# A change to a kernel

A Trainium2 kernel in raw Bass. Each change is traced through the code before it is run; then its result is given, and at the end why.

## The inputs

From the reference program:

~~~python
D_MODEL = 1024
BATCH = 1
SEQ = 2048
DEPTH = 1
GDN_HEADS = 4
GDN_DK = 128
GDN_DV = 128
CONV_K = 4
CHUNK = 64
ATTN_HEADS = 8
ATTN_DH = 64
DILATED_PAIRS = ((128, 1), (512, 4), (2048, 16))
QBLK = 128
NUM_BUCKETS = 32
REL_MAX_DIST = 2048
N_GROUPS = 4
EXPERTS_PER_GROUP = 8
N_EXPERTS = N_GROUPS * EXPERTS_PER_GROUP
TOP_K = 2
D_EXPERT = 256
MOE_BLK = 128
EPS = 1e-6
NEG_INF = -1e30
GDN_QK_W = GDN_HEADS * GDN_DK
GDN_V_W = GDN_HEADS * GDN_DV
ATTN_W = ATTN_HEADS * ATTN_DH
MIX_W = GDN_V_W + ATTN_W
GDN_CONV_W = 2 * GDN_QK_W + GDN_V_W
IN_COLS = GDN_CONV_W + GDN_V_W + 2 * GDN_HEADS + 3 * ATTN_W
kernel_name = "hybrid_gdn_dilated_attn_hmoe_block"
_drawn_inputs = setup_inputs
def setup_inputs(seed: int = 0) -> dict:
    key = jax.random.key(seed)
    ks = jax.random.split(key, 22)
    f32 = jnp.float32
    D = D_MODEL
    def nrm(k, shape, scale):
        return jax.random.normal(k, shape, f32) * scale
    dt = jnp.exp(jax.random.uniform(ks[8], (DEPTH, GDN_HEADS), f32, math.log(1e-3), math.log(1e-1)))
    return {
        "x": nrm(ks[0], (BATCH, SEQ, D), 1.0),
        "c": nrm(ks[1], (BATCH, D), 1.0),
        "w_ada": nrm(ks[2], (DEPTH, D, 6 * D), 0.5 * D ** -0.5),
        "b_ada": nrm(ks[3], (DEPTH, 6 * D), 0.02),
        "norm_mix": 1.0 + nrm(ks[4], (DEPTH, D), 0.02),
        "w_in": nrm(ks[5], (DEPTH, D, IN_COLS), D ** -0.5),
        "w_conv": nrm(ks[6], (DEPTH, CONV_K, GDN_CONV_W), CONV_K ** -0.5),
        "a_log": jnp.log(jax.random.uniform(ks[7], (DEPTH, GDN_HEADS), f32, 1.0, 16.0)),
        "dt_bias": dt + jnp.log(-jnp.expm1(-dt)),
        "gdn_norm": 1.0 + nrm(ks[9], (DEPTH, GDN_DV), 0.02),
        "attn_norm": 1.0 + nrm(ks[10], (DEPTH, ATTN_W), 0.02),
        "w_out": nrm(ks[11], (DEPTH, MIX_W, D), MIX_W ** -0.5),
        "rel_bias": nrm(ks[12], (NUM_BUCKETS, ATTN_HEADS), 0.5),
        "norm_ffn": 1.0 + nrm(ks[13], (DEPTH, D), 0.02),
        "w_router_group": nrm(ks[14], (DEPTH, D, N_GROUPS), D ** -0.5),
        "w_router_expert": nrm(ks[15], (DEPTH, D, N_EXPERTS), D ** -0.5),
        "w_gate": nrm(ks[16], (DEPTH, N_EXPERTS, D, D_EXPERT), D ** -0.5),
        "w_up": nrm(ks[17], (DEPTH, N_EXPERTS, D, D_EXPERT), D ** -0.5),
        "w_down": nrm(ks[18], (DEPTH, N_EXPERTS, D_EXPERT, D), D_EXPERT ** -0.5),
        "norm_final": 1.0 + nrm(ks[19], (D,), 0.02),
    }
def setup_inputs(seed=0):
    import zlib
    import numpy as np
    out = dict(_drawn_inputs(seed))
    spreads = {}
    factors = {'norm_mix': 3.374,
     'gdn_norm': 4.375,
     'attn_norm': 3.958,
     'norm_ffn': 2.683,
     'norm_final': 2.801}
    for name, (base, spread) in spreads.items():
        noise = np.random.default_rng([zlib.crc32(name.encode()), seed]).standard_normal(out[name].shape)
        drawn = base * np.exp(spread * noise) if base else spread * noise
        out[name] = __import__('jax').numpy.asarray(drawn.astype(out[name].dtype))
    for name, factor in factors.items():
        out[name] = (out[name] * factor).astype(out[name].dtype)
    return out
~~~

## The kernel

This version passes the check below. Parts that the changes do not touch are left out, as marked.

~~~python
import concourse.bass as bass
from concourse import mybir
from contextlib import ExitStack, contextmanager
F32 = mybir.dt.float32
I32 = mybir.dt.int32
U32 = mybir.dt.uint32
ALU = mybir.AluOpType
ACT = mybir.ActivationFunctionType
AX = mybir.AxisListType
P = 128
T = 2048
NT = T // P
D = 1024
KD = D // P
EPS = 1e-6
NEG = -1e30
BANK = 512
GH = 4
GW = GH * P
CONV = 4
NCONV = 3 * GH
AH = 8
# ... lines 23 to 27 left out
NE = 32
# ... lines 29 to 47 left out
NWB = 4
# ... lines 49 to 77 left out
class Chain:
# ... lines 79 to 85 left out
    def loop(self, times, per):
        start, self.n = self.base + self.n, 0
        with self.eng.Fori(0, times) as i:
            self.base = i * per + start
            yield i
            assert self.n == per, (self.n, per)
        self.base, self.n = start + times * per, 0
class Signal:
    def __init__(self, sem, step, credit):
        self.inc, self.step, self.credit = (sem, step), step, credit
    def n(self, n):
        return self.inc[0], n * self.step + self.credit * self.step
class Room:
    def __init__(self, nc, tag):
        self.nc, self.tag, self.ctx, self.all, self.sem_list = nc, tag, ExitStack(), [], []
# ... lines 101 to 108 left out
        return self.ctx.enter_context(self.nc.sbuf_tensor(f"{self.tag}_{name}", shape, dt))
    def plain(self, name):
        self.sem_list.append(self.nc.alloc_semaphore(name=f"{self.tag}_{name}"))
        return self.sem_list[-1]
    def sig(self, name, step=1, credit=1):
        s = Signal(self.plain(name), step, credit)
        self.all.append(s)
        return s
    def sigs(self, name, n=2, step=1, credit=1):
        return [self.sig(f"{name}{k}", step, credit) for k in range(n)]
    def block(self):
        for s in self.all:
            self.nc.sync.sem_inc(s.inc[0], s.step * s.credit)
# ... lines 122 to 130 left out
def condition_and_project(nc, m, a):
    HALVES = 2
    KH = KD // HALVES
    NW, NX = 3, 3
    BLOCKS = 6 * D // BANK
    FIRST = 2 * D // BANK
    THIRD = NTOK // 3
    ZB = GW - THIRD
    VB = THIRD - ZB
    ROW_A, ROW_B, ROW_C, ROW_M = 4, 5, 6, 7
    with Room(nc, "cp") as R:
# ... lines 142 to 154 left out
        ps = m.ps
        S = R.sigs
        c_in, cst_in, wt_in, nrm_in = R.sig("c_in", 16), R.sig("cst_in", 16), R.sig("wt_in", 16), R.sig("nrm_in", 16)
        w_in, bb_in, x_in = S("w_in", NW, 16), S("bb_in", 2, 16), S("x_in", NX, 16)
# ... lines 159 to 164 left out
        with R.block() as block:
            @block.sync
            def _(sp):
# ... lines 168 to 172 left out
                def load_bias(n):
                    if n >= 2:
                        sp.wait_ge(*mod_ready.n(n - 1))
                    sp.dma_start(bb[:, n % 2, :], row_bc(a["b_ada"], BANK, n * BANK)).then_inc(*bb_in[n % 2].inc)
                def load_x(t):
                    if t >= NX:
                        sp.wait_ge(*xg_ready.n(t - NX + 1))
                    sp.dma_start(x[:, t % NX, :], a["x"][t]).then_inc(*x_in[t % NX].inc)
# ... lines 181 to 221 left out
            def _(pe):
# ... lines 223 to 237 left out
                pe.wait_ge(*wt_in.n(KD // 2))
                for t in range(NT):
# ... lines 240 to 244 left out
                    for g, (read, done) in enumerate(((za_ready, a_done), (vb_ready, b_done), (ba_ready, c_done))):
# ... lines 246 to 248 left out
                        last.then_inc(*done.inc)
                over_partitions(BLOCKS - 1)
            @block.scalar
            def _(act):
                link = Chain(act, act_self)
                def squares(t):
                    b = t % NX
                    act.wait_ge(*x_in[b].n(t // NX + 1))
                    if t >= NX:
                        act.wait_ge(*xg_ready.n(t - NX + 1))
                    link(nc.scalar.activation(junk[:, :], x[:, b, :], ACT.Square, accum_out=ss[:, b:b + 1]))
                    nc.scalar.activation(ss[:, b:b + 1], ss[:, b:b + 1], ACT.Sqrt, bias=eps[:, :], scale=1.0 / D).then_inc(*std_ready.inc)
                def take_ht(t):
                    b = t % 2
                    act.wait_ge(*tr_done.n(t + 1))
                    nc.scalar.copy(m.ht[:, :, t * P:(t + 1) * P], ps[:, 2 * b:2 * b + 2, :].rearrange("p a (k n) -> p (a k) n", n=P)).then_inc(*ht_ready.inc)
# ... lines 265 to 268 left out
                for t in range(NT):
# ... lines 270 to 278 left out
                    nc.scalar.activation(z[:, b, THIRD:GW], ps[:, ROW_B, 0:ZB], ACT.Silu).then_inc(*zb_ready.inc)
                    act.wait_ge(*v_out[b].n(t // 2))
                    nc.scalar.copy(v[:, b, 0:VB], ps[:, ROW_B, ZB:THIRD]).then_inc(*vb_ready.inc)
            @block.vector
            def _(dve):
                link = Chain(dve, dve_self)
                V = nc.vector
                def weigh(n):
                    blk, half = n // HALVES, n % HALVES
                    to = acc[:, blk % 2, :]
                    dve.wait_ge(*w_in[n % NW].n(n // NW + 1))
                    if half == 0 and blk >= 2:
                        dve.wait_ge(*sum_done.n(blk - 1))
                    for k in range(KH):
                        by = ct[:, half * KH + k:half * KH + k + 1]
                        if half == 0 and k == 0:
                            ins = V.tensor_scalar(to, w[:, n % NW, k, :], by, None, ALU.mult)
                        else:
                            ins = V.scalar_tensor_tensor(to, w[:, n % NW, k, :], by, to, ALU.mult, ALU.add)
                        if k < KH - 1:
                            link(ins)
                    ins.then_inc(*w_used.inc)
                    dve.wait_ge(*w_used.n(n + 1))
                    if half == HALVES - 1:
                        dve.sem_inc(*acc_ready.inc)
# ... lines 304 to 349 left out
def project_channels(nc, m, a):
# ... lines 351 to 355 left out
    with Room(nc, "pc") as R:
# ... lines 357 to 377 left out
        early = qkv[0:AH, :, :, :].rearrange("p b c n -> p (b c n)")
# ... lines 379 to 381 left out
        ps = m.ps
        ROWS, KKQ, KT, VT, NTB = 2, 3, 5, 6, 7
        SUM, LAST = 5, 6
        S = R.sigs
        small_in, zeroed = R.sig("small_in", 16), R.sig("zeroed")
        y_ready, sp_ready, g_ready, sums_done, diff_ready, eg_ready, nbe_ready = (R.sig(n) for n in ("y_ready", "sp_ready", "g_ready", "sums_done", "diff_ready", "eg_ready", "nbe_ready"))
# ... lines 388 to 398 left out
        last = ps[:, LAST, 0:NT * GH]
# ... lines 400 to 414 left out
        with R.block() as block:
# ... lines 416 to 603 left out
            def _(act):
# ... lines 605 to 629 left out
                def squares(c):
                    for n, (bank, first, done, ready) in enumerate(((KT, GH, kt_done, ksq_ready), (NTB, 0, qt_done, qsq_ready))):
                        act.wait_ge(*done.n(c + 1))
                        act.wait_ge(*ready.n(c))
                        for h in range(GH):
                            ins = nc.scalar.activation(junk[:, n, hs(h)], ps[:, bank, hs(h)], ACT.Square, accum_out=m.ssq[:, c, first + h:first + h + 1])
                        ins.then_inc(*ready.inc)
# ... lines 637 to 671 left out
            def _(dve):
# ... lines 673 to 703 left out
                def differences(c):
                    b = c % 2
                    dve.wait_ge(*rows_done.n(c + 1))
                    if c >= 2:
                        dve.wait_ge(*n_ready.n(c - 1))
                        dve.wait_ge(*aqk_ready.n(c - 1))
                    dve.wait_ge(*aqk_out[b].n(c // 2))
                    for h in range(GH):
                        V.scalar_tensor_tensor(d1[:, b, hs(h)], ps[:, ROWS, hs(h)], tab(m.gsum, c, h), m.cst[:, C_PS:C_PS + P], ALU.subtract, ALU.add)
                        ins = V.scalar_tensor_tensor(d2[:, b, hs(h)], ps[:, ROWS, hs(h)], tab(m.gsum, c, h), m.cst[:, C_NI:C_NI + P], ALU.subtract, ALU.add)
                    ins.then_inc(*dd_ready.inc)
# ... lines 715 to 775 left out
def deltanet(nc, m, a):
    with Room(nc, "gd") as R:
# ... lines 778 to 788 left out
        ps = m.ps
        Y, ZZ, ZT, KS, U, DS, O = 0, 1, 2, 3, 4, 5, 6
        S = R.sigs
# ... lines 792 to 1049 left out
def attention(nc, m, a):
# ... lines 1051 to 1059 left out
    def units(eng):
        prev = None
        for run in RUNS:
            times, types = run[2], run[3]
# ... lines 1064 to 1079 left out
    def place(unit):
        (_, branch, _, _, first), i, j = unit
        return branch, BR[branch][0], first(i, j)
    with Room(nc, "at") as R:
# ... lines 1084 to 1092 left out
        ps = m.ps
# ... lines 1094 to 1098 left out
        with R.block() as block:
            @block.sync
            def _(sp):
                for unit, prev in units(sp):
# ... lines 1103 to 1112 left out
                    if not unit:
                        for b in range(2):
                            sp.wait_ge(*out[b].n(UNITS // 2 - 1))
                            sp.dma_start(m.my[:, b, 0:GW], m.y_d[b]).then_inc(*tile_in.inc)
# ... lines 1117 to 1128 left out
            def _(pool):
                for unit, prev in units(pool):
                    if unit:
                        b, n, n2 = numbers(unit)
                        lo = first_key(unit)
# ... lines 1134 to 1136 left out
                        nc.gpsimd.tensor_copy(kb[:, b, :, lo:], qk[:, STEPS:, bass.DynSlice(first - (P - lo) * dil, 2 * P - lo, step=dil)]).then_inc(*k_ready[b].inc)
            @block.tensor
            def _(pe):
                def scores(unit, s):
                    b, n, n2 = numbers(unit)
                    lo = first_key(unit)
# ... lines 1143 to 1186 left out
            def _(dve):
                for unit, prev in units(dve):
                    if unit:
                        b, n, n2 = numbers(unit)
                        lo = first_key(unit)
                        for s in range(STEPS):
# ... lines 1193 to 1195 left out
                            nc.vector.scalar_tensor_tensor(p[:, s, :, lo:], ps[:, 2 * e:2 * e + 2, lo:2 * P], DH ** -0.5, bias[:, unit[0][1], 2 * s:2 * s + 2, lo:], ALU.mult, ALU.add).then_inc(*s_read[e].inc)
                            dve.wait_ge(*s_read[e].n(c + 1))
                            nc.vector.tensor_reduce(low[:, b, 2 * s:2 * s + 2], p[:, s, :, lo:], AX.X, ALU.max, negate=True).then_inc(*max_ready[e].inc)
# ... lines 1199 to 1206 left out
            def _(act):
                def take_pt(unit, s):
# ... lines 1209 to 1212 left out
                    nc.scalar.copy(pt[:, e, :, k:, :], ps[:, 4 + e, :].rearrange("p (h k n) -> p h k n", h=2, k=2)[:, :, k:, :]).then_inc(*pt_ready[e].inc)
# ... lines 1214 to 1218 left out
                for unit, prev in units(act):
                    for s in range(STEPS):
# ... lines 1221 to 1224 left out
                        if unit:
                            b, n, n2 = numbers(unit)
                            e, c, lo = s % 2, n2 + s // 2, first_key(unit)
# ... lines 1228 to 1233 left out
def is_tile(t, n):
    return isinstance(t, int) and t == n
def after(b, q):
    return 1 - b, q + b
def before(b, q):
    return 1 - b, q - 1 + b
def mix_and_route(nc, m, a):
    OW = AW + 2 * AH
    LW = NG + NE
    PAIRS = NT // 2
    BIG = 64.0
    with Room(nc, "mo") as R:
# ... lines 1246 to 1252 left out
        lo = R.sb("lo", [P, 2, AH])
        den = R.sb("den", [P, 2, AH])
        ss = R.sb("ss", [P, 2, 2])
        yt = R.sb("yt", [P, 2, KD, P])
# ... lines 1257 to 1272 left out
        pad, padi, ends, le = R.sb("pad", [P, NE]), R.sb("padi", [P, NE], I32), R.sb("ends", [P, NE]), R.sb("le", [P, NE])
# ... lines 1274 to 1277 left out
        ps = m.ps
        S = R.sigs
        eps_set = R.sig("eps_set")
        tile_in, x_in = S("tile_in", 2, 16), S("x_in", 2, 16)
        diff_ready, exp_ready, sum_ready, sq_ready, y_ready = S("diff_ready"), S("exp_ready"), S("sum_ready"), S("sq_ready"), S("y_ready")
        yt_done, yt_ready, w_done = S("yt_done"), S("yt_ready"), S("w_done")
        x2_ready, xsq_ready, h_ready = S("x2_ready"), S("xsq_ready"), S("h_ready")
# ... lines 1285 to 1290 stand in the diff
        dve_self, act_self = R.plain("dve_self"), R.plain("act_self")
        gate, gain2, shift2 = m.mod[:, 2 * D:3 * D], m.mod[:, 4 * D:5 * D], m.mod[:, 3 * D:4 * D]
        def over(ap, n):
            return ap.unsqueeze(2).to_broadcast([P, ap.shape[1], n])
        def steps(loop):
            for t in range(4):
                yield t, t % 2, t // 2
            with loop(NT // 2 - 3) as i:
                yield i * 2 + 4, 0, i + 2
# ... lines 1300 to 1305 stand in the diff
            return isinstance(t, int) and t < 4
        with R.block() as block:
            @block.sync
            def _(sp):
                def load_y(t, b, q):
                    sp.wait_ge(*yt_done[b].n(q))
                    sp.dma_start(y[:, b, 0:GW], one(m.y_d, t)).then_inc(*tile_in[b].inc)
                    src = m.o_d[:, bass.ds(t, 1), :, :].rearrange("n a p w -> p (n a) w")
                    sp.dma_start(o[:, b, :, :], src).then_inc(*tile_in[b].inc)
                def load_x(t, b, q):
# ... lines 1316 to 1318 left out
                    sp.dma_start(x[:, b, :], one(a["x"], t)).then_inc(*x_in[b].inc)
# ... lines 1320 to 1332 left out
                for e in range(NWB):
                    sp.dma_start(m.big[:, e * WGU:(e + 1) * WGU].rearrange("p (k n) -> p k n", k=KD), a["w_gate_up"][e]).then_inc(*first_in.inc)
                sp.wait_ge(*zero_out.n(2))
                sp.wait_ge(*first_in.n(NWB))
# ... lines 1337 to 1355 left out
            def _(pe):
                def transposes(src, bank, done):
                    for k in range(KD):
                        last = nc.tensor.transpose(ps[:, bank + k // 4, (k % 4) * P:(k % 4 + 1) * P], src[:, k * P:(k + 1) * P], m.ident)
                    last.then_inc(*done.inc)
                def turn_y(b, q):
                    pe.wait_ge(*y_ready[b].n(q + 1))
                    b1, q1 = before(b, q)
                    pe.wait_ge(*yt_ready[b1].n(q1 + 1))
                    transposes(y[:, b, :], 0, yt_done[b])
                def turn_h(b, q):
                    pe.wait_ge(*h_ready[b].n(q + 1))
                    b1, q1 = before(b, q)
                    pe.wait_ge(*lg_ready[b1].n(q1 + 1))
                    transposes(h[:, b, :], 6, ht_done[b])
                def logits(b, q):
                    pe.wait_ge(*ht_ready[b].n(q + 1))
# ... lines 1373 to 1413 stand in the diff
                for n in range(2):
                    nc.tensor.transpose(ps[:, 1 + n, 0:P], lists[:, :, n], m.ident).then_inc(*e_done.inc)
            @block.vector
            def _(dve):
# ... lines 1418 to 1430 stand in the diff
                    link(V.reciprocal(den[:, b, :], den[:, b, :]))
                    link(V.tensor_tensor(wt[:, b, :, :], wt[:, b, :, :], den[:, b, :].unsqueeze(1).to_broadcast([P, NB, AH]), ALU.mult))
                    for n in range(NB):
                        on = o[:, b, n, 0:AW].rearrange("p (h d) -> p h d", h=AH)
                        ins = V.tensor_tensor(on, on, wt[:, b, n, :].unsqueeze(2).to_broadcast([P, AH, DH]), ALU.mult)
# ... lines 1436 to 1451 stand in the diff
                    link(V.scalar_tensor_tensor(h[:, b, :], x[:, b, :], ss[:, b, 1:2], gain2, ALU.mult, ALU.mult))
                    V.tensor_tensor(h[:, b, :], h[:, b, :], shift2, ALU.add).then_inc(*h_ready[b].inc)
# ... lines 1454 to 1459 left out
                def choose(q):
                    dve.wait_ge(*lg_ready[0].n(q + 1))
                    dve.wait_ge(*lg_ready[1].n(q + 1))
                    link(V.tensor_copy(lg[:, :, :].rearrange("p t n -> p (t n)"), m.lg[:, bass.ds(q * (2 * LW), 2 * LW)]))
                    gl = lg[:, :, 0:NG]
                    link(V.tensor_reduce(gm[:, :], gl, AX.X, ALU.max))
                    link(V.tensor_tensor(ex[:, :, 0:NG], gl, over(gm[:, :], NG), ALU.subtract))
                    first_of(gone[:, :, :], gl, gm[:, :], NG)
                    link(V.tensor_scalar(gone[:, :, :], gone[:, :, :], -NEG, NEG, ALU.mult, ALU.add))
                    for t in range(2):
                        ins = V.tensor_tensor(el[:, t, :].rearrange("p (g j) -> p g j", g=NG), lg[:, t, NG:].rearrange("p (g j) -> p g j", g=NG), gone[:, t, :].unsqueeze(2).to_broadcast([P, NG, EG]), ALU.add)
                    link(ins)
                    for n in range(2):
                        link(V.tensor_reduce(mx[:, n, :], el[:, :, :], AX.X, ALU.max))
                        first_of(hot[:, n, :, :], el[:, :, :], mx[:, n, :], NE)
                        if n == 0:
                            link(V.scalar_tensor_tensor(el[:, :, :], hot[:, 0, :, :], 2 * NEG, el[:, :, :], ALU.mult, ALU.add))
                    V.tensor_tensor(both[:, :, :], hot[:, 0, :, :], hot[:, 1, :, :], ALU.add).then_inc(*both_ready.inc)
                    V.tensor_tensor(ex[:, :, NG], mx[:, 1, :], mx[:, 0, :], ALU.subtract).then_inc(*sub_ready.inc)
                def place(q):
                    dve.wait_ge(*chance_ready.n(q + 1))
                    dve.wait_ge(*ranks_ready.n(q + 1))
                    link(V.tensor_tensor(base[:, 1, :], base[:, 0, :], ranks[:, 1, 0, :], ALU.add))
                    link(V.tensor_tensor(base[:, 2, :], base[:, 1, :], ranks[:, 1, 1, :], ALU.add))
                    link(V.tensor_tensor(where[:, :, :], ranks[:, 0, :, :], base[:, 0:2, :], ALU.add))
                    link(V.tensor_copy(base[:, 0, :], base[:, 2, :]))
                    for n in range(2):
                        ins = V.tensor_tensor(at[:, n, :, :], hot[:, n, :, :], where[:, :, :], ALU.mult)
                    link(ins)
                    for n in range(2):
                        ins = V.tensor_reduce(destf[:, n, :], at[:, n, :, :], AX.X, ALU.add)
                    link(ins)
                    dve.wait_ge(*scattered.n(q))
                    link(V.tensor_copy(dest[:, :, :], destf[:, :, :]))
                    link(V.tensor_reduce(gs[:, :], ex[:, :, 0:NG], AX.X, ALU.add))
                    link(V.scalar_tensor_tensor(gs[:, :], ex[:, :, NG], 1.0, gs[:, :], ALU.add, ALU.mult))
                    link(V.reciprocal(slots[:, 0, :, 1], gs[:, :]))
                    link(V.tensor_tensor(slots[:, 1, :, 1], slots[:, 0, :, 1], ex[:, :, NG], ALU.mult))
                    for n in range(2):
                        ins = V.tensor_copy(slots[:, n, :, 0], tok[:, :])
                    link(ins)
                    V.tensor_scalar(tok[:, :], tok[:, :], float(2 * P), None, ALU.add).then_inc(*pos_ready.inc)
                    dve.wait_ge(*pos_ready.n(q + 1))
                iota = m.cst[:, C_IOTA:C_IOTA + NE]
                V.memset(zero[:, :], 0.0).then_inc(*zero_set.inc)
                link(V.tensor_scalar(rev[:, :], iota, -1.0, BIG, ALU.mult, ALU.add))
                link(V.tensor_scalar(base[:, 0, :], iota, float(T), None, ALU.mult))
# ... lines 1507 to 1543 stand in the diff
                link(V.tensor_scalar(padi[:, :], padi[:, :], 7, None, ALU.arith_shift_right))
                link(V.tensor_copy(pad[:, :], padi[:, :]))
                link(V.tensor_tensor_scan(ends[:, :], m.ones[:, 0:NE], pad[:, :], 0.0, ALU.mult, ALU.add))
                number = m.cst[:, C_TOK:C_TOK + 1]
                link(V.tensor_scalar(le[:, :], ends[:, :], number, None, ALU.is_le))
                link(V.tensor_reduce(col[:, 0:1], le[:, :], AX.X, ALU.add))
                V.tensor_scalar(eb[:, :], m.ones, col[:, 0:1], None, ALU.mult).then_inc(*e_ready.inc)
                link(V.tensor_tensor(le[:, :], le[:, :], pad[:, :], ALU.mult))
                link(V.tensor_reduce(col[:, 1:2], le[:, :], AX.X, ALU.add))
                link(V.tensor_tensor(col[:, 1:2], number, col[:, 1:2], ALU.subtract))
                link(V.scalar_tensor_tensor(col[:, 2:3], col[:, 0:1], float(NT), col[:, 1:2], ALU.mult, ALU.add))
                V.tensor_copy(coli[:, :], col[:, 2:3]).then_inc(*row_ready.inc)
                link(V.tensor_copy(m.by_expert[:, NWB:NE], ends[:, 0:NE - NWB]))
                link(V.tensor_scalar(pad[:, 0:1], ends[:, NE - 1:NE], -1.0, None, ALU.add))
                link(V.tensor_copy(padi[:, 0:1], pad[:, 0:1]))
                link(V.tensor_scalar(m.pairs[:, 0:1], padi[:, 0:1], 1, None, ALU.arith_shift_right))
                dve.wait_ge(*e_done.n(1))
                link(V.tensor_scalar(byb[:, :], ps[:, 0, 0:NBLK], float(NE - 1), None, ALU.min))
                link(V.tensor_copy(bybi[:, :], byb[:, :]))
                link(V.tensor_scalar(m.by_block[:, 1, :], bybi[:, :], NWB - 1, None, ALU.bitwise_and))
# ... lines 1564 to 1569 left out
            def _(act):
                link = Chain(act, act_self)
                act.wait_ge(*eps_set.n(1))
# ... lines 1573 to 1584 stand in the diff
                    nc.scalar.copy(yt[:, b, :, :].rearrange("p k n -> p (k n)"), ps[:, 0:2, :].rearrange("p k n -> p (k n)")).then_inc(*yt_ready[b].inc)
                def take_ht(b, q):
                    act.wait_ge(*ht_done[b].n(q + 1))
                    act.wait_ge(*lg_done[b].n(q))
                    nc.scalar.copy(ht[:, b, :, :].rearrange("p k n -> p (k n)"), ps[:, 6:8, :].rearrange("p k n -> p (k n)")).then_inc(*ht_ready[b].inc)
                def take_logits(t, b, q):
                    act.wait_ge(*lg_done[b].n(q + 1))
                    nc.scalar.copy(m.lg[:, bass.ds(t * LW, LW)], ps[:, 6, 0:LW]).then_inc(*lg_ready[b].inc)
                def take_ranks(q):
# ... lines 1594 to 1634 stand in the diff
def experts(nc, m, a):
    with Room(nc, "ex") as R:
        idx, to = R.sb("idx", [P, 2], I32), R.sb("to", [P, 2], I32)
        by = R.sb("by", [P, 2])
        xg = R.sb("xg", [P, 2, D])
        xt = R.sb("xt", [P, 2, KD, P])
        wgu = m.big
        wd = R.sb("wd", [P, NWB * (DE // P) * D])
# ... lines 1643 to 1647 left out
        ps = m.ps
        S = R.sigs
        idx_ready, xg_in, seen = S("idx_ready"), [R.plain("xg_in0"), R.plain("xg_in1")], R.plain("seen")
        zero_set, seen_sp = R.sig("zero_set"), R.plain("seen_sp")
        wgu_in, wd_in = S("wgu_in", NWB, 16), S("wd_in", NWB, 16)
        gu_loaded, d_loaded = R.sig("gu_loaded"), R.sig("d_loaded")
        gu_done, y_done = R.sig("gu_done"), R.sig("y_done")
        xt_done, xt_ready, sg_ready, hid_ready = S("xt_done"), S("xt_ready"), S("sg_ready"), S("hid_ready")
        ht_done, ht_ready, y_ready, out = S("ht_done"), S("ht_ready"), S("y_ready"), [R.plain("out0"), R.plain("out1")]
        added = R.sig("added")
        gate = m.mod[:, 5 * D:6 * D]
        WD = DE // P * D
        def blocks(eng):
            pairs = eng.value_load(m.pairs[0:1, 0:1], min_val=1, max_val=NBLK // 2 - 1)
            yield 0, 0, 0, True, False
            with eng.Fori(0, NBLK // 2 - 1) as i:
                with eng.If(i < pairs):
                    yield i * 2 + 1, 1, i, False, False
                    yield i * 2 + 2, 0, i + 1, False, False
            yield pairs * 2 + 1, 1, pairs, False, True
        with R.block() as block:
            @block.sync
            def _(sp):
                def arrived(b, gu, down):
                    sp.wait_ge(*wgu_in[b].n(gu))
                    sp.sem_inc(*gu_loaded.inc)
                    sp.wait_ge(*wd_in[b].n(down))
                    sp.sem_inc(*d_loaded.inc)
                def load_down(e, b):
                    sp.dma_start(wd[:, b * WD:(b + 1) * WD].rearrange("p (k n) -> p k n", k=DE // P), one(a["w_down"], e)).then_inc(*wd_in[b].inc)
                for b in range(NWB):
                    load_down(b, b)
                for b in range(NWB - 1):
                    arrived(b, 0, 1)
                with sp.Fori(0, NE // NWB - 1) as i:
                    for b in range(NWB):
                        e = NWB * i + (NWB + b)
                        free = sp.value_load(m.by_expert[0:1, bass.ds(e, 1)], min_val=0, max_val=NBLK)
# ... lines 1686 to 1695 stand in the diff
                rows = m.h_d.rearrange("t p n -> (t p) n")
                sums = m.acc_d.rearrange("t p n -> (t p) n")
                def gather(b, q):
# ... lines 1699 to 1704 left out
                def add_y(b, q):
                    pool.wait_ge(out[1 - b], q * 16 + 16)
                    pool.sem_inc(*added.inc)
                    pool.wait_ge(*y_ready[b].n(q + 1))
# ... lines 1709 to 1726 left out
            def _(pe):
# ... lines 1728 to 1744 left out
                def down(b, q, started, half):
# ... lines 1746 to 1748 left out
                    pe.wait_ge(*y_ready[b1].n(q1 + 1))
# ... lines 1750 to 1755 left out
                for t, b, q, head, tail in blocks(pe):
# ... lines 1757 to 1768 left out
                    last.then_inc(*ht_done[b].inc)
# ... lines 1770 to 1773 left out
            def _(act):
                def take_x(t, b, q):
# ... lines 1776 to 1778 left out
                    nc.scalar.copy(xt[:, b, :, :].rearrange("p k n -> p (k n)"), ps[:, 0:2, :].rearrange("p k n -> p (k n)")).then_inc(*xt_ready[b].inc)
                take_x(0, 0, 0)
                for t, b, q, head, tail in blocks(act):
# ... lines 1782 to 1786 left out
                    act.wait_ge(*ht_done[b].n(q + 1))
                    if not is_tile(t, 0) and not is_tile(t, 1):
                        act.wait_ge(*y_done.n(t - 1))
                    nc.scalar.copy(hidt[:, b, :, :].rearrange("p k n -> p (k n)"), ps[:, 4, 0:DE]).then_inc(*ht_ready[b].inc)
            @block.vector
            def _(dve):
                nc.vector.memset(zero[:, :], 0.0).then_inc(*zero_set.inc)
                def take_y(t, b, q):
# ... lines 1795 to 1797 left out
                    nc.vector.scalar_tensor_tensor(y[:, b, :], ps[:, 6:8, :].rearrange("p n w -> p (n w)"), m.slot_gate[:, bass.ds(t, 1)], gate, ALU.mult, ALU.mult).then_inc(*y_ready[b].inc)
# ... lines 1799 to 1802 left out
                for t, b, q, head, tail in blocks(dve):
                    dve.wait_ge(*gu_done.n(t + 1))
                    dve.wait_ge(*sg_ready[b].n(q + 1))
                    dve.wait_ge(*ht_done[b].n(q))
# ... lines 1807 to 1813 left out
def finish(nc, m, a):
    NBUF = 4
    with Room(nc, "fi") as R:
# ... lines 1817 to 1823 left out
        x_in, out = R.sigs("x_in", NBUF, 16), R.sigs("out", NBUF, 16)
        sq_ready, o_ready = R.sig("sq_ready"), R.sig("o_ready")
        dve_self, act_self = R.plain("dve_self"), R.plain("act_self")
        with R.block() as block:
            @block.sync
            def _(sp):
                def load(t):
                    if t >= NBUF:
                        sp.wait_ge(*o_ready.n(t - NBUF + 1))
                    sp.dma_start(x[:, t % NBUF, :], m.acc_d[t]).then_inc(*x_in[t % NBUF].inc)
# ... lines 1834 to 1846 left out
            def _(act):
                link = Chain(act, act_self)
                act.wait_ge(*eps_set.n(1))
                for t in range(NT):
                    b = t % NBUF
                    act.wait_ge(*x_in[b].n(t // NBUF + 1))
# ... lines 1853 to 1855 left out
            def _(dve):
# ... lines 1857 to 1859 left out
                for t in range(NT):
# ... lines 1861 to 1863 left out
                    dve.wait_ge(*x_in[b].n(t // NBUF + 1))
# ... lines 1865 to 1891 left out
        m.ps = ctx.enter_context(nc.psum_tensor("ps", [P, 8, BANK], F32))
        m.ident, m.ones = m.cst[:, C_ID:C_ID + P], m.cst[:, C_ONE:C_ONE + P]
# ... lines 1894 to 1958 left out
~~~

## The check

Each version is built for the chip and then run in the instruction-level simulator with its race detector on. The run must end, and the outputs must be finite and agree with the reference within bounds. A version can fail by a data race, a semaphore race, a deadlock, NaN or inf, wrong values, a read of memory that it has not written, or a refusal by the build. The simulator fills memory that was never written with NaN and refuses most reads of bytes that still belong to an earlier tile. The race detector takes semaphore waits and drains, with what follows from them, as order. Queue order serves between TensorE's matmuls and transposes, except in the row-tile case below; on another engine it does not order a compute instruction's write after an earlier compute instruction's read, whatever the distance. It also counts as data races, when nothing orders them, two engines on one PSUM bank and 32-partition quadrant, reads included; two matmuls from different row tiles of one tiling mode into one bank and quadrant; and two Pool instructions in which different Q7 cores both read or both write the same 16 partitions, the cores being counted from each operand's start partition. A wait on an engine's compute instruction covers its earlier compute instructions. Most reads of SBUF or PSUM bytes last written under another tensor's name are refused, padding included.

## Change 1, to the kernel above

~~~diff
--- before.py
+++ after.py
@@ -1285,6 +1285,7 @@
         h_out, x2_out = S("h_out", 2, 16), S("x2_out", 2, 16)
         ht_done, ht_ready, lg_done, lg_ready = S("ht_done"), S("ht_ready"), S("lg_done"), S("lg_ready")
         both_ready, sub_ready, chance_ready, ranks_done, ranks_ready, pos_ready, scattered = (R.sig(n) for n in ("both_ready", "sub_ready", "part_ready", "ranks_done", "ranks_ready", "pos_ready", "scattered"))
+        turned, half_taken, half_done = R.sig("turned"), R.sig("half_taken"), R.sig("half_done")
         zero_set, zero_out, first_in = R.sig("zero_set"), R.sig("zero_out", 16), R.sig("first_in", 16)
         row_ready, lists_ready, e_ready, e_done = R.sig("row_ready"), R.sig("lists_ready"), R.sig("e_ready"), R.sig("e_done")
         seen, seen_sp, slot_out, lists_in = R.plain("seen"), R.plain("seen_sp"), R.plain("slot_out"), R.plain("lists_in")
@@ -1300,6 +1301,16 @@
                 yield i * 2 + 5, 1, i + 2
             yield NT - 2, 0, NT // 2 - 1
             yield NT - 1, 1, NT // 2 - 1
+        def slots_of(loop):
+            for t in range(5):
+                yield t, t % 2, t // 2
+            with loop(PAIRS - 4) as i:
+                yield i * 2 + 5, 1, i + 2
+                yield i * 2 + 6, 0, i + 3
+            for t in range(13, NT):
+                yield t, t % 2, t // 2
+        def has(t, d):
+            return not isinstance(t, int) or 0 <= t + d < NT
         def first_two(t):
             return is_tile(t, 0) or is_tile(t, 1)
         def early(t):
@@ -1373,41 +1384,64 @@
                     for k in range(KD):
                         last = nc.tensor.matmul(ps[:, 6, 0:LW], ht[:, b, k, :], wr[:, k, :], start=(k == 0), stop=(k == KD - 1))
                     last.then_inc(*lg_done[b].inc)
+                def part(b, ks, ns):
+                    for n in ns:
+                        for k in ks:
+                            last = nc.tensor.matmul(ps[:, 2 + 2 * b + n, :], yt[:, b, k, :], w[:, k, n * BANK:(n + 1) * BANK], start=(k == 0), stop=(k == KD - 1))
+                    return last
                 def out(b, q):
                     pe.wait_ge(*yt_ready[b].n(q + 1))
                     pe.wait_ge(*x2_ready[b].n(q))
-                    for n in range(2):
-                        for k in range(KD):
-                            last = nc.tensor.matmul(ps[:, 2 + 2 * b + n, :], yt[:, b, k, :], w[:, k, n * BANK:(n + 1) * BANK], start=(k == 0), stop=(k == KD - 1))
-                    last.then_inc(*w_done[b].inc)
+                    part(b, range(KD), range(2)).then_inc(*w_done[b].inc)
+                def turn_half(b, h, done):
+                    for k in range(KD // 2):
+                        last = nc.tensor.transpose(ps[:, b, k * P:(k + 1) * P], y[:, b, h * GW + k * P:h * GW + (k + 1) * P], m.ident)
+                    last.then_inc(*done.inc)
                 def places(q):
                     pe.wait_ge(*both_ready.n(q + 1))
                     pe.wait_ge(*ranks_ready.n(q))
                     rows = both[:, :, :].rearrange("p t e -> p (t e)")
                     nc.tensor.matmul(ps[:, 7, 0:2 * NE], m.cst[:, C_US:C_US + P], rows, start=True, stop=True)
                     nc.tensor.matmul(ps[:, 7, 2 * NE:4 * NE], m.ones, rows, start=True, stop=True).then_inc(*ranks_done.inc)
-                turn_y(0, 0)
+                for b in range(2):
+                    turn_half(b, 0, turned)
+                for b in range(2):
+                    pe.wait_ge(*half_taken.n(b + 1))
+                    part(b, range(KD // 2), range(2))
+                    pe.wait_ge(*y_ready[b].n(1))
+                    turn_half(b, 1, yt_done[b])
+                for b in range(2):
+                    if b == 1:
+                        turn_y(0, 1)
+                    pe.wait_ge(*yt_ready[b].n(1))
+                    part(b, range(KD // 2, KD), range(2)).then_inc(*w_done[b].inc)
                 for t, b, q in steps(lambda times: pe.Fori(0, times)):
-                    if is_tile(t, 0):
-                        out(b, q)
+                    if first_two(t):
+                        continue
+                    if not is_tile(t, NT - 1):
                         turn_y(*after(b, q))
-                    else:
-                        if not is_tile(t, NT - 1):
-                            turn_y(*after(b, q))
-                        if b == 1 and not early(t):
-                            pe.wait_ge(*ranks_ready.n(q - 1))
-                        if not first_two(t):
-                            turn_h(b, q - 1)
-                        out(b, q)
-                    if not first_two(t):
-                        logits(b, q - 1)
+                    if b == 1 and not early(t):
+                        pe.wait_ge(*ranks_ready.n(q - 1))
+                    turn_h(b, q - 1)
+                    if is_tile(t, NT - 1):
+                        break
+                    out(b, q)
+                    logits(b, q - 1)
                     if b == 0 and not early(t):
                         places(q - 2)
-                for b in range(2):
-                    turn_h(b, PAIRS - 1)
-                    logits(b, PAIRS - 1)
-                places(PAIRS - 2)
-                places(PAIRS - 1)
+                q = PAIRS - 1
+                pe.wait_ge(*yt_ready[1].n(q + 1))
+                pe.wait_ge(*x2_ready[1].n(q))
+                part(1, range(KD), range(1)).then_inc(*half_done.inc)
+                logits(1, q - 1)
+                turn_h(0, q)
+                part(1, range(KD), range(1, 2)).then_inc(*w_done[1].inc)
+                logits(0, q)
+                places(q - 1)
+                pe.wait_ge(*ranks_ready.n(q))
+                turn_h(1, q)
+                logits(1, q)
+                places(q)
                 pe.wait_ge(*e_ready.n(1))
                 nc.tensor.matmul(ps[:, 0, 0:NBLK], eb[:, :], m.ident[:, 0:NBLK], start=True, stop=True).then_inc(*e_done.inc)
                 pe.wait_ge(*lists_ready.n(1))
@@ -1418,13 +1452,14 @@
                 link = Chain(dve, dve_self)
                 V = nc.vector
                 V.memset(eps[:, :], EPS).then_inc(*eps_set.inc)
-                def put_together(b, q):
+                def differences(b, q):
                     low = o[:, b, :, AW:AW + AH]
                     if not is_tile(q, 0):
                         dve.wait_ge(*tile_in[b].n(2 * q))
                     link(V.tensor_tensor(lo[:, b, :], low[:, 0, :], low[:, 1, :], ALU.min))
                     link(V.tensor_tensor(lo[:, b, :], lo[:, b, :], low[:, 2, :], ALU.min))
                     V.tensor_tensor(wt[:, b, :, :], lo[:, b, :].unsqueeze(1).to_broadcast([P, NB, AH]), low, ALU.subtract).then_inc(*diff_ready[b].inc)
+                def weigh(b, q):
                     dve.wait_ge(*exp_ready[b].n(q + 1))
                     link(V.tensor_tensor(ws[:, b, :, :], wt[:, b, :, :], o[:, b, :, AW + AH:OW], ALU.mult))
                     link(V.tensor_reduce(den[:, b, :], ws[:, b, :, :].rearrange("p n h -> p h n"), AX.X, ALU.add))
@@ -1436,16 +1471,20 @@
                     link(ins)
                     link(V.tensor_tensor(o[:, b, 0, 0:AW], o[:, b, 0, 0:AW], o[:, b, 1, 0:AW], ALU.add))
                     V.tensor_tensor(o[:, b, 0, 0:AW], o[:, b, 0, 0:AW], o[:, b, 2, 0:AW], ALU.add).then_inc(*sum_ready[b].inc)
+                def normed(b, q):
                     dve.wait_ge(*sq_ready[b].n(q + 1))
                     link(V.reciprocal(ss[:, b, 0:1], ss[:, b, 0:1]))
                     V.scalar_tensor_tensor(y[:, b, GW:2 * GW], o[:, b, 0, 0:AW], ss[:, b, 0:1], gain[:, :], ALU.mult, ALU.mult).then_inc(*y_ready[b].inc)
-                def residual(b, q):
+                def gated(b, lo, hi):
+                    link(V.tensor_tensor(h[:, b, lo * BANK:hi * BANK], ps[:, 2 + 2 * b + lo:2 + 2 * b + hi, :].rearrange("p n w -> p (n w)"), gate[:, lo * BANK:hi * BANK], ALU.mult))
+                    return V.tensor_tensor(x[:, b, lo * BANK:hi * BANK], x[:, b, lo * BANK:hi * BANK], h[:, b, lo * BANK:hi * BANK], ALU.add)
+                def add_out(b, q):
                     dve.wait_ge(*w_done[b].n(q + 1))
                     dve.wait_ge(*h_out[b].n(q))
                     dve.wait_ge(*ht_done[b].n(q))
-                    link(V.tensor_tensor(h[:, b, :], ps[:, 2 + 2 * b:4 + 2 * b, :].rearrange("p n w -> p (n w)"), gate, ALU.mult))
                     dve.wait_ge(*x_in[b].n(q + 1))
-                    V.tensor_tensor(x[:, b, :], x[:, b, :], h[:, b, :], ALU.add).then_inc(*x2_ready[b].inc)
+                    gated(b, 0, 2).then_inc(*x2_ready[b].inc)
+                def router_in(b, q):
                     dve.wait_ge(*x2_ready[b].n(q + 1))
                     dve.wait_ge(*xsq_ready[b].n(q + 1))
                     link(V.reciprocal(ss[:, b, 1:2], ss[:, b, 1:2]))
@@ -1507,37 +1546,38 @@
                 link(V.tensor_copy(tok[:, :], m.cst[:, C_TOK:C_TOK + 2]))
                 link(V.memset(m.by_expert[:, 0:NWB], 0))
                 PT, RS, CH, PL = 9, 3, 20, 12
-                put_together(0, 0)
-                put_together(1, 0)
-                put_together(0, 1)
-                residual(0, 0)
-                put_together(1, 1)
-                residual(1, 0)
-                put_together(0, 2)
-                residual(0, 1)
-                put_together(1, 2)
-                residual(1, 1)
-                put_together(0, 3)
-                choose(0)
-                with link.loop(PAIRS - 4, 2 * (PT + RS) + CH + PL) as i:
-                    residual(0, i + 2)
-                    put_together(1, i + 3)
-                    place(i)
-                    residual(1, i + 2)
-                    put_together(0, i + 4)
-                    choose(i + 1)
-                residual(0, PAIRS - 2)
-                put_together(1, PAIRS - 1)
-                place(PAIRS - 4)
-                residual(1, PAIRS - 2)
-                choose(PAIRS - 3)
-                residual(0, PAIRS - 1)
-                place(PAIRS - 3)
-                residual(1, PAIRS - 1)
-                choose(PAIRS - 2)
-                place(PAIRS - 2)
-                choose(PAIRS - 1)
-                place(PAIRS - 1)
+                differences(0, 0)
+                differences(1, 0)
+                for b in range(2):
+                    weigh(b, 0)
+                    normed(b, 0)
+                differences(0, 1)
+                for t, b, q in slots_of(lambda times: link.loop(times, 2 * (PT + RS) + CH + PL)):
+                    if has(t, -1):
+                        add_out(*before(b, q))
+                    if has(t, 2):
+                        weigh(b, q + 1)
+                    if not early(t):
+                        (place if b == 1 else choose)(q - 2)
+                    if has(t, -1):
+                        router_in(*before(b, q))
+                    if has(t, 2):
+                        normed(b, q + 1)
+                    if has(t, 3):
+                        differences(1 - b, q + 1 + b)
+                q = PAIRS - 1
+                dve.wait_ge(*half_done.n(1))
+                dve.wait_ge(*h_out[1].n(q))
+                dve.wait_ge(*ht_done[1].n(q))
+                dve.wait_ge(*x_in[1].n(q + 1))
+                gated(1, 0, 1)
+                choose(q - 1)
+                dve.wait_ge(*w_done[1].n(q + 1))
+                gated(1, 1, 2).then_inc(*x2_ready[1].inc)
+                router_in(1, q)
+                place(q - 1)
+                choose(q)
+                place(q)
                 link(V.scalar_tensor_tensor(pad[:, :], iota, -float(T), base[:, 2, :], ALU.mult, ALU.add))
                 link(V.tensor_scalar(pad[:, :], pad[:, :], float(P - 1), None, ALU.add))
                 link(V.tensor_copy(padi[:, :], pad[:, :]))
@@ -1573,12 +1613,15 @@
                 def chances(q):
                     act.wait_ge(*sub_ready.n(q + 1))
                     nc.scalar.activation(ex[:, :, :], ex[:, :, :], ACT.Exp).then_inc(*chance_ready.inc)
-                def put_together(b, q):
+                def powers(b, q):
                     act.wait_ge(*diff_ready[b].n(q + 1))
                     nc.scalar.activation(wt[:, b, :, :], wt[:, b, :, :], ACT.Exp).then_inc(*exp_ready[b].inc)
+                def squares(b, q):
                     act.wait_ge(*sum_ready[b].n(q + 1))
                     link(nc.scalar.activation(junk[:, 0:AW], o[:, b, 0, 0:AW], ACT.Square, accum_out=ss[:, b, 0:1]))
                     nc.scalar.activation(ss[:, b, 0:1], ss[:, b, 0:1], ACT.Sqrt, bias=eps[:, :], scale=1.0 / AW).then_inc(*sq_ready[b].inc)
+                def take_half(b, h, done):
+                    nc.scalar.copy(yt[:, b, h * KD // 2:(h + 1) * KD // 2, :].rearrange("p k n -> p (k n)"), ps[:, b, :]).then_inc(*done.inc)
                 def take_yt(b, q):
                     act.wait_ge(*yt_done[b].n(q + 1))
                     act.wait_ge(*w_done[b].n(q))
@@ -1594,41 +1637,59 @@
                     act.wait_ge(*ranks_done.n(q + 1))
                     act.wait_ge(*pos_ready.n(q))
                     nc.scalar.copy(ranks[:, :, :, :].rearrange("p a t e -> p (a t e)"), ps[:, 7, 0:4 * NE]).then_inc(*ranks_ready.inc)
-                def residual(t, b, q):
+                def x2_squares(b, q):
                     act.wait_ge(*x2_ready[b].n(q + 1))
                     link(nc.scalar.activation(junk[:, :], x[:, b, :], ACT.Square, accum_out=ss[:, b, 1:2]))
                     nc.scalar.activation(ss[:, b, 1:2], ss[:, b, 1:2], ACT.Sqrt, bias=eps[:, :], scale=1.0 / D).then_inc(*xsq_ready[b].inc)
+                def store_x2(t, b):
                     act.dma_start(one(m.acc_d, t), x[:, b, :]).then_inc(*x2_out[b].inc)
+                def store_h(t, b, q):
                     act.wait_ge(*h_ready[b].n(q + 1))
                     act.dma_start(one(m.h_d, t), h[:, b, :]).then_inc(*h_out[b].inc)
-                put_together(0, 0)
-                take_yt(0, 0)
-                put_together(1, 0)
-                for t, b, q in steps(lambda times: link.loop(times, 4)):
-                    late = is_tile(t, NT - 2) or is_tile(t, NT - 1)
-                    if not is_tile(t, NT - 1):
+                for b in range(2):
+                    act.wait_ge(*turned.n(b + 1))
+                    take_half(b, 0, half_taken)
+                powers(0, 0)
+                powers(1, 0)
+                squares(0, 0)
+                act.wait_ge(*yt_done[0].n(1))
+                take_half(0, 1, yt_ready[0])
+                squares(1, 0)
+                powers(0, 1)
+                act.wait_ge(*yt_done[1].n(1))
+                take_half(1, 1, yt_ready[1])
+                for t, b, q in slots_of(lambda times: link.loop(times, 4)):
+                    if not is_tile(t, 0) and has(t, 1):
                         take_yt(*after(b, q))
-                    if not first_two(t):
+                    if has(t, -2):
                         take_ht(b, q - 1)
-                    if not is_tile(t, 0):
-                        residual(t - 1, *before(b, q))
-                    if b == 1 and not early(t):
+                    if has(t, -1):
+                        x2_squares(*before(b, q))
+                        store_x2(t - 1, 1 - b)
+                    if has(t, 2):
+                        squares(b, q + 1)
+                    if has(t, -1):
+                        store_h(t - 1, *before(b, q))
+                    if b == 0 and not early(t):
                         chances(q - 2)
-                    if not late:
-                        put_together(b, q + 1)
-                    if not first_two(t):
+                    if has(t, 3):
+                        powers(1 - b, q + 1 + b)
+                    if has(t, -2):
                         take_logits(t - 2, b, q - 1)
                     if b == 0 and not early(t):
                         take_ranks(q - 2)
                 q = PAIRS - 1
                 take_ht(0, q)
+                x2_squares(1, q)
                 take_logits(NT - 2, 0, q)
-                residual(NT - 1, 1, q)
+                take_ranks(q - 1)
+                chances(q - 1)
+                store_x2(NT - 1, 1)
                 take_ht(1, q)
+                store_h(NT - 1, 1, q)
                 take_logits(NT - 1, 1, q)
-                for n in (q - 1, q):
-                    chances(n)
-                    take_ranks(n)
+                chances(q)
+                take_ranks(q)
                 for b in range(2):
                     act.wait_ge(*h_out[b].n(NT // 2))
                     act.wait_ge(*x2_out[b].n(NT // 2))
@@ -1686,10 +1747,10 @@
                         sp.wait_ge(*gu_done.n(free))
                         sp.sem_inc(seen_sp, 1)
                         sp.dma_start(wgu[:, b * WGU:(b + 1) * WGU].rearrange("p (k n) -> p k n", k=KD), one(a["w_gate_up"], e)).then_inc(*wgu_in[b].inc)
+                        arrived((b - 1) % NWB, i + (1 if b else 0), i + (2 if b else 1))
                         sp.wait_ge(*y_done.n(free))
                         sp.sem_inc(seen_sp, 1)
                         load_down(e, b)
-                        arrived((b - 1) % NWB, i + (1 if b else 0), i + (2 if b else 1))
                 arrived(NWB - 1, NE // NWB - 1, NE // NWB)
             @block.gpsimd
             def _(pool):
~~~

### Trace

**Step 1, the hunks.**
- New signals `turned`, `half_taken`, `half_done`.
- `slots_of`, `has`: tiles 0..4, a loop for 5..12, then 13..15.
- PE: `part` splits output matmuls by k and bank (banks 2..5). `turn_half` puts four transposes in bank b. New prologue and new tail.
- DVE: `put_together` becomes `differences`/`weigh`/`normed`; `residual` becomes `add_out`/`router_in` over `gated`. Touches `o`, `wt`, `lo`, `ss`, `y`, `h`, `x`.
- ACT: `powers`, `squares`, `take_half`, `x2_squares`, `store_x2`, `store_h`, reordered.
- `experts`: `arrived` moves ahead of the `y_done` wait on SP.

**Step 2, PE prologue.** Does `turn_half(b, 0, turned)` read loaded bytes? It reads `y[:, b, 0:512]` with no wait. Attention issues `sp.dma_start(m.my[:, b, 0:GW], m.y_d[b])` for both b, and the passing DVE code skips `tile_in` at q=0. The declaration of `y` and the end of attention are left out. Nothing printed puts another writer there before that read, and `normed` writes only columns 512..1023.
Bank 0 is copied by ACT after `turned.n(1)` while PE writes bank 1. PE rewrites bank b only after `half_taken.n(b + 1)`, so the copy is over. `take_half` slices k as 0:4 and 4:8; PE reads 0:4 while ACT writes 4:8, which are disjoint.

**Step 3, split accumulation.** Is the partial sum kept? `part(b, range(4), ...)` starts at k=0 in banks 2+2b and 3+2b. Transposes in between touch banks 0 and 1 only. The Trainium skill's PSUM page says that a start clears only its own bank and quadrants, so k=4..7 add. `w_done[b]` rises once, to 1. `turn_y(0, 1)` waits `y_ready[0].n(2)` and `yt_ready[1].n(1)`; `yt_ready[0].n(1)` was waited before, so banks 0 and 1 are both free.

**Step 4, DVE counts.** `differences` links 2, `weigh` 6, `normed` 1: PT=9. `gated` links 1, `router_in` 2: RS=3. A loop trip holds two of each plus one `place` and one `choose`, matching `2 * (PT + RS) + CH + PL`. ACT links `squares` and `x2_squares` in each of two slots, which gives 4.

**Step 5, indices.** Slot 0 does weigh(0,1), normed(0,1), differences(1,1). Slot 4 does choose(0), slot 5 place(0). Loop i=3 covers t=11, place(3), and t=12, choose(4) and differences(1,7), the last tile. Slots 13, 14, 15 do place(4), choose(5), place(5). The tail does choose(6), place(6), choose(7), place(7). `add_out` covers tile 14 at slot 15 and the tail covers tile 15. Nothing is skipped or doubled.

**Step 6, first trips.** ACT: two half copies, powers(0,0), powers(1,0), squares(0,0), the second half of tile 0, squares(1,0), powers(0,1). DVE: the differences, then weigh/normed for each b, then differences(0,1). The last needs load_y(2), which waits `yt_done[0].n(1)`, given by `turn_half(0, 1)`. No cycle there.
Slot 0 asks for tile 3's `tile_in[1].n(2)` before `add_out(0, 0)`, where formerly residual(0,0) came first. load_y(3) waits only `yt_done[1].n(1)`, available. Whether SP issues it ahead of load_x(2), which may wait on tile 0's residual, is decided in lines 1316-1318 and 1320-1332, left out. This stays an open risk of a hang.

**Step 7, middle trip, t=7 (b=1, q=3).** PE turn_y(8) needs normed(8), slot 6; turn_h(5) needs `router_in(5)`, slot 6, and lg_ready of tile 4, ACT slot 6. It also waits `ranks_ready.n(2)`, from places(1) at PE t=6 and take_ranks(1) at ACT slot 6. DVE add_out(6) needs out(6) at PE t=6, h_out of tile 4 from slot 5, and ht_done of tile 4 at PE t=6. place(1) needs chances(1), slot 6. ACT squares(9) needs weigh(9), fed by powers(9) in slot 6. All run forwards in time.

**Step 8, buffer reuse.** Can `differences` overwrite `wt` or `lo` still in use? Slot t handles tile t+3; the same parity's tile t+1 was weighed in slot t-1, ending in linked instructions, and its `exp_ready` wait implies its `diff_ready`. A reload of `o` follows yt_done, which follows y_ready and hence sq_ready. `h` is guarded by `h_out` and `ht_done` before `gated`. ACT's rewrite of `ss[:, b, 0:1]` waits for the new `sum_ready`, later on DVE than the old `normed` read.

**Step 9, PE tail.** Tile 15's first half goes to bank 4 after `x2_ready[1].n(7)`; DVE reads bank 4 after `half_done.n(1)` while PE writes bank 5. `turn_h(0, 7)` takes banks 6 and 7 after `lg_ready[1].n(7)`, and `ranks_ready.n(6)` was waited at t=15. places(6) writes bank 7 after logits(0,7) waited ht_ready, so the copy out is finished. turn_h(1,7) has `ranks_ready.n(7)` and `lg_ready[0].n(8)` in front.

**Step 10, tail for a cycle.** DVE choose(6) needs both lg_ready at 7, the later of them given by ACT slot 15 after PE's logits(1,6). `w_done[1].n(8)` needs turn_h(0,7), hence router_in(0,7), done in slot 15. ACT's x2_squares(1,7) then proceeds, take_logits(14) and take_ranks(6) follow `both_ready` at 7 and `pos_ready.n(6)`, then chances(6). Tile 15's turn_h, copy and logits lead to choose(7), chances(7), take_ranks(7) and place(7). All values are reached.
`gated(1, 0, 1)` leaves its add without an increment, but the later `x2_ready[1].n(8)` on the same engine covers it, for ACT and DVE alike.

**Step 11, other rules.** DVE ops still have one PSUM input. `both` and `ex` are rewritten by choose(q) only after place(q-1) waited on ranks and chances. `break` leaves `steps` at its last yield, outside the loop context.

**Step 12, experts.** `arrived((b - 1) % NWB, ...)` waits on DMAs of slot b-1, issued one trip before; for b=0, `arrived(3, i, i + 1)` names loads from the previous round. Publishing them before the `y_done` wait removes a dependency.

**Step 13, weighing.** The printed lines close every race and index question. The riskiest new access is DVE's read of bank 4 during PE's work on tile 15, closed by `dve.wait_ge(*half_done.n(1))`. What remains is SP's hidden load order against the earlier `differences` of tile t+3. The forecast is a pass, with a deadlock as the main alternative.

Verdict before the run: it passes the check (chance of passing: 73 in 100).

### Result

The version failed with a semaphore race.

~~~text
SemaphoreRace: SP (I-10163) increments semaphore 146:mo_turned from 2 to 3 and is not ordered after Activation (I-11733)'s wait for it >= 2, which can be met by PE (I-10315) (incremented it to 1), PE (I-10319) (incremented it to 2) and also by PE (I-10315) (incremented it to 1) and this update: on hardware the wait may pass after either.
~~~

## Trying a fix

The message says that SP raises `mo_turned` from 2 to 3 unordered after Activation's wait for 2. `R.sig("turned")` carries credit 1, which `block` adds by `nc.sync.sem_inc`, and `turned.n(1)` is 2. The new PE prologue issues `turn_half(b, 0, turned)` twice with no printed wait on SP, so PE can bring the count to 1 and 2 before the credit. The wait passes on both PE increments, or on one plus the credit. `half_taken` has the same slip: Activation raises it twice, unordered after its own credit, while PE waits for 2. A repair must make each first wait need one particular set of increments. One signal per buffer, raised once, does so for both signals without changing how credits are given.

~~~diff
--- before.py
+++ after.py
@@ -1286,5 +1286,5 @@
         ht_done, ht_ready, lg_done, lg_ready = S("ht_done"), S("ht_ready"), S("lg_done"), S("lg_ready")
         both_ready, sub_ready, chance_ready, ranks_done, ranks_ready, pos_ready, scattered = (R.sig(n) for n in ("both_ready", "sub_ready", "part_ready", "ranks_done", "ranks_ready", "pos_ready", "scattered"))
-        turned, half_taken, half_done = R.sig("turned"), R.sig("half_taken"), R.sig("half_done")
+        turned, half_taken, half_done = S("turned"), S("half_taken"), R.sig("half_done")
         zero_set, zero_out, first_in = R.sig("zero_set"), R.sig("zero_out", 16), R.sig("first_in", 16)
         row_ready, lists_ready, e_ready, e_done = R.sig("row_ready"), R.sig("lists_ready"), R.sig("e_ready"), R.sig("e_done")
@@ -1405,7 +1405,7 @@
                     nc.tensor.matmul(ps[:, 7, 2 * NE:4 * NE], m.ones, rows, start=True, stop=True).then_inc(*ranks_done.inc)
                 for b in range(2):
-                    turn_half(b, 0, turned)
+                    turn_half(b, 0, turned[b])
                 for b in range(2):
-                    pe.wait_ge(*half_taken.n(b + 1))
+                    pe.wait_ge(*half_taken[b].n(1))
                     part(b, range(KD // 2), range(2))
                     pe.wait_ge(*y_ready[b].n(1))
@@ -1648,6 +1648,6 @@
                     act.dma_start(one(m.h_d, t), h[:, b, :]).then_inc(*h_out[b].inc)
                 for b in range(2):
-                    act.wait_ge(*turned.n(b + 1))
-                    take_half(b, 0, half_taken)
+                    act.wait_ge(*turned[b].n(1))
+                    take_half(b, 0, half_taken[b])
                 powers(0, 0)
                 powers(1, 0)
~~~

Each of the four semaphores now receives exactly two increments, the credit and one from its engine, and its only wait is for 2, so both are always counted and none is left over. The same transposes and copies stay ordered. `half_done` is already raised only once. Two more semaphores are needed, which likely fit. The main risk is a second fault hidden by the first, above all SP's load order against the earlier `differences`. Chance of passing: 77 in 100.

The patched version passed the check.

The run confirms the cause for `turned`. `half_taken` was mended in the same patch and no run tested it alone. The patched version was not run on a chip. The patch removes the race that the message reports: each wait for 2 now needs the credit and one engine's increment. The data were ordered without it, so what it gains is that the checker accepts the program, not another result. SP's credit thus always precedes the first half copies, and no part of the change is given up. That two more semaphores fit was a guess, which the build bore out.

## Why change 1 failed

The deciding rule is the checker's, for a wait for at least a count: an increment that the wait did not count, but that could have met it in place of one it counted, is safe only when it is ordered after the wait, or after the increments that the wait counted. SP's credit was ordered after neither.

Before the change these transposes were signalled by `yt_done[b]`, one signal per buffer. Its second raise follows `y_ready[b].n(2)`, and so a `tile_in` wait on DMAs that SP issues after its credits.

By the code's arithmetic either way of reaching 2 includes the first PE increment, and 3 needs all three. That is reasoning, not run.

On a chip. Only the checker objects to this; by the code and the pages no harm to the result on a chip follows (not run).

The trace in hindsight. No step visited the credit. Step 2 took `turned.n(1)` as simply meaning that bank 0 is done, and checked only the data, which is indeed safe. It never listed who increments the semaphore.

Step 3's "to 1" also leaves the credit out: it holds as the argument of `n`, while the semaphore itself stands at 2. Step 13's claim that the printed lines close every race question was false, since the race lies in printed lines.

The older prologue began with `turn_y(0, 0)`, which waits on `y_ready` and on `yt_ready` at its credit. `eps_set` is raised by its producer once in the printed code, so its wait for 2 needs both increments.

Step 6's open worry over SP's load order did not come about: the patched version keeps that order of `differences` and runs to the end.

To carry over. When a new signal starts with a credit from another engine, list every increment, and for each wait find every set of increments that can reach its count. Each increment outside such a set that could take the place of one inside it must be ordered after the wait or after the increments in the set. Here the producer could raise the signal twice before anything ordered the credit. Safe data does not clear the semaphore rule of the checker.
